# A change to a kernel

A Trainium2 kernel in raw Bass. Each change is traced through the code before it is run; then its result is given, and at the end why.

## The inputs

From the reference program:

~~~python
D_MODEL = 1024
BATCH = 1
SEQ = 512
DEPTH = 2
N_EVEN = (DEPTH + 1) // 2
N_ODD = DEPTH // 2
MEM_LEN = 256
NORM_EPS = 1e-6
MLA_HEADS = 8
MLA_NOPE = 64
MLA_ROPE = 32
MLA_QK = MLA_NOPE + MLA_ROPE
MLA_V = 64
MLA_Q_RANK = 384
MLA_KV_RANK = 256
ROPE_BASE = 10000.0
Q_BLOCK = 128
RW_HEADS = 8
RW_HEAD = 64
RW_DIM = RW_HEADS * RW_HEAD
RW_DECAY_LORA = 64
RW_AAA_LORA = 64
RW_GATE_LORA = 128
RW_LN_EPS = 64e-5
MLA_IN = MLA_Q_RANK + MLA_KV_RANK + MLA_ROPE
RW_IN = 3 * RW_DIM + RW_DECAY_LORA + RW_AAA_LORA + RW_GATE_LORA
EVEN_IN = MLA_IN + RW_IN
EVEN_MIX = MLA_HEADS * MLA_V + RW_DIM
SSM_INNER = 2 * D_MODEL
SSM_HEAD = 64
SSM_HEADS = SSM_INNER // SSM_HEAD
SSM_GROUPS = 4
SSM_STATE = 128
SSM_CONV = 4
SSM_CHUNK = 256
SSM_CONV_DIM = SSM_INNER + 2 * SSM_GROUPS * SSM_STATE
ODD_IN = SSM_INNER + SSM_CONV_DIM + SSM_HEADS
X_HEADS = 4
X_HEAD = 128
X_DIM = X_HEADS * X_HEAD
FFN_HIDDEN = -((-8 * D_MODEL) // (3 * 256)) * 256
CHUNK = 64
HEAD_DIM = 64
H_SPARSE = 8
def setup_inputs(seed=0):
    out = dict(first_inputs(seed))
    for name, value in second_inputs(seed + 1).items():
        if name != "x":
            out[name + "_2"] = value
    return out
def setup_inputs(seed=0):
    import zlib
    import numpy as np
    out = dict(_drawn_inputs(seed))
    spreads = {}
    factors = {'mla_q_norm': 6.497,
     'mla_kv_norm': 4.877,
     'mla_q_hnorm': 6.539,
     'mla_k_hnorm': 7.034,
     'rw_a0': 2.773,
     'rw_ln_b': 4.328,
     'ssm_conv_b': 2.854,
     'xa_norm_x': 6.011,
     'xa_norm_mem': 4.43,
     'xa_q_hnorm': 6.008,
     'xa_k_hnorm': 6.376,
     'mod_b_2': 4.435,
     'norm1_g_2': 7.006,
     'norm2_g_2': 5.481,
     'forget_bias_2': 2.905,
     'conv_b_2': 8.0,
     'final_g_2': 2.729}
    for name, (base, spread) in spreads.items():
        noise = np.random.default_rng([zlib.crc32(name.encode()), seed]).standard_normal(out[name].shape)
        drawn = base * np.exp(spread * noise) if base else spread * noise
        out[name] = jnp.asarray(drawn.astype(out[name].dtype))
    for name, factor in factors.items():
        out[name] = (out[name] * factor).astype(out[name].dtype)
    return out
~~~

## The kernel

This version passes the check below. Parts that the changes do not touch are left out, as marked.

~~~python
from contextlib import ExitStack
import numpy as np
import concourse.bass as bass
from concourse import mybir
F32 = mybir.dt.float32
F32R = mybir.dt.float32r
I32 = mybir.dt.int32
ALU = mybir.AluOpType
ACT = mybir.ActivationFunctionType
AX = mybir.AxisListType.X
ds = bass.ds
P = 128
S = 512
ST = S // P
# ... lines 15 to 20 left out
H_MLA, NOPE, ROPE, V_MLA = 8, 64, 32, 64
# ... lines 22 to 28 left out
INNER, GROUPS, STATE, SSM_H, CONV = 2048, 4, 128, 32, 4
XBC = INNER + 2 * GROUPS * STATE
# ... lines 31 to 41 left out
A_WORK = A_CONST + 5760
# ... lines 43 to 48 left out
    def __init__(self, W, widths, col0=0, pair=0, tokens=0, parts=None):
        self.KT = W.shape[0] // P
        self.view = W.rearrange("(t p) n -> p t n", p=P)
        self.widths, self.tokens = list(widths), tokens
        self.parts = []
        at = col0
# ... lines 55 to 70 left out
        self.eng, self.sem, self.base, self.n = eng, sem, 0, 0
# ... lines 72 to 79 left out
class K:
# ... lines 81 to 88 left out
        self.W = ctx.enter_context(nc.sbuf_tensor("work", [P, A_END - A_WORK], F32))
        assert nc.sbuf_base == work + 4 * (A_END - A_WORK)
        self.PS = ctx.enter_context(nc.psum_tensor("banks", [P, 8, 512], F32))
# ... lines 92 to 95 left out
        self.X = self.view(A_X, 8, 512)
# ... lines 97 to 100 left out
        self.at = 0
    def view(self, off, *dims):
        n = int(np.prod(dims))
        if off < A_WORK:
            assert off + n <= A_WORK, (off, dims)
            return self.shaped(self.A[:, off:off + n], dims)
        assert off + n <= A_END, (off, dims)
        return self.shaped(self.W[:, off - A_WORK:off - A_WORK + n], dims)
    def split_view(self, off, *dims):
        n = int(np.prod(dims))
        if (off, n) not in self.aliases:
            assert off + n <= (A_WORK if off < A_WORK else A_END), (off, dims)
            self.aliases[off, n] = self.nc.alloc_sbuf_tensor_at(f"split_{off}_{n}", [P, n], F32R,
                                                                offset=self.work_base + 4 * (off - A_WORK))
        return self.shaped(self.aliases[off, n][:, 0:n], dims)
# ... lines 116 to 178 left out
    def signals(self, n):
        out, self.free = self.free[:n], self.free[n:]
        return out if n > 1 else out[0]
class Stream:
# ... lines 183 to 194 left out
        first = jobs[0][0].slice0
# ... lines 196 to 214 left out
    def weights(self, s, half):
# ... lines 216 to 304 left out
        link = Link(dve, self.step)
# ... lines 306 to 340 left out
    flush, rate, after = None, 2, None
    def of(self, stream, job):
        self.stream, self.job = stream, job
    def signals(self, st):
        self.freed = st.signals(1)
# ... lines 346 to 364 left out
    def __init__(self, dst, after=None, flush=None, side=None, spreads=None):
        self.dst, self.after, self.flush, self.side, self.spreads = dst, after, flush, side, spreads
    def signals(self, st):
        self.freed = st.signals(1)
        if self.side:
            self.side.signals(st)
# ... lines 371 to 388 left out
    def __init__(self, T, src, hi, lo, after=None):
        self.T, self.src, self.hi, self.lo, self.after = T, src, hi, lo, after
    def signals(self, st):
        self.rounded, self.halved = st.signals(2)
# ... lines 393 to 411 left out
        self.k, self.T, self.src, self.gain, self.shift, self.turn = k, T, src, gain, shift, 0
# ... lines 413 to 420 left out
    def signals(self, st):
        (self.squared, self.summed, self.averaged, self.rooted, self.laid, self.spread, self.scaled, self.rounded,
         self.halved) = st.signals(9)
    def follow(self, norm, turn):
        self.turn = turn
# ... lines 426 to 435 left out
        self.bank = bank
# ... lines 437 to 504 left out
    def signals(self, st):
        self.rms.signals(st)
# ... lines 507 to 519 left out
        self.k, self.rms, self.gate, self.after, self.flush, self.rms_later = k, rms, gate, after, flush, rms_later
        self.ahead, self.rider = ahead, rider
    def signals(self, st):
        self.added = st.signals(1)
        if self.rms:
            self.rms.signals(st)
# ... lines 526 to 588 left out
        self.W = k.dram["mod_w_2"][l].rearrange("(t p) n -> p t n", p=P)
    def signals(self, st):
        self.first_loaded, self.second_loaded, self.first_used, self.summed, self.made, self.added = st.signals(6)
# ... lines 592 to 664 left out
class Forget:
# ... lines 666 to 672 left out
    def signals(self, st):
        self.step, self.ready, self.bent, self.summed, self.staged, self.turned, self.rounded, self.done = st.signals(8)
# ... lines 675 to 691 left out
        self.link = link = Link(dve, self.step)
# ... lines 693 to 706 left out
        for first in (0, self.LOW):
# ... lines 708 to 710 left out
    def turn(self, pe, bank):
# ... lines 712 to 730 left out
    def __init__(self, k, heads, scale, work_at, hi, lo, dk, dv, key_tiles, ready, masked=False, idle_first=0):
        self.idle_first = idle_first
        self.k, self.heads, self.scale, self.hi, self.lo, self.ready = k, heads, scale, hi, lo, ready
        self.dk, self.dv, self.key_tiles, self.masked = dk, dv, key_tiles, masked
# ... lines 735 to 741 left out
        self.end = take.at
    def signals(self, st):
        (self.q_turned, self.q_ready, self.k_turned, self.k_ready, self.scored, self.peaked, self.exped, self.p_turned,
         self.p_taken, self.mixed, self.out_done, self.o_turned, self.o_rounded, self.o_ready, self.step) = st.signals(15)
# ... lines 746 to 916 left out
    def out(self, dve, link, u):
        h, t = divmod(u, ST)
        p, part = divmod(h, self.per)
        if t == 0 and part == 0 and p >= 2:
            dve.wait_ge(self.o_turned, p - 1)
        dve.wait_ge(self.mixed, u + 1)
        link.wait()
        dve.tensor_scalar(self.out_tiles[p % 2][:, t, part * self.dv:(part + 1) * self.dv],
                          self.bank(self.OB[u % 2])[:, 0:self.dv], self.inv[:, u % 8:u % 8 + 1], None,
                          ALU.mult).then_inc(self.out_done, 1)
# ... lines 927 to 930 left out
        H, link = len(self.heads), Link(dve, self.step)
# ... lines 932 to 956 left out
        self.k, self.heads, self.scale, self.hi, self.lo, self.aside = k, heads, scale, hi, lo, aside
        self.dk = self.dv = HD
        self.key_tiles, self.masked, self.per = (lambda t: t + 1), True, 2
        self.units = len(heads) * ST
        tiles = [k.split_view(at, S) for at in split_at]
        self.qs, self.kh, self.kl = tiles[0:2], tiles[2:4], tiles[4:6]
# ... lines 963 to 967 left out
    def signals(self, st):
        super().signals(st)
        self.q_rounded, self.k_rounded, self.q_staged, self.k_staged = st.signals(4)
# ... lines 971 to 1019 left out
        bank, q = self.bank(self.SB[u % 2])[:, 0:n], slice(t * P, (t + 1) * P)
# ... lines 1021 to 1059 left out
    def __init__(self, k, hid_hi, hid_lo, sg_at, rider, rider0, after=None, flush=None):
        self.k, self.hi, self.lo, self.after, self.flush = k, hid_hi, hid_lo, after, flush
        self.sg = k.view(sg_at, 4, S)
        self.rider, self.rider0 = rider, rider0
    def signals(self, st):
        self.bent, self.gated, self.made, self.rounded, self.halved = st.signals(5)
        if self.rider0 == 0:
            self.rider.signals(st)
# ... lines 1068 to 1115 left out
    def __init__(self, k, l, tile0, hid_hi, hid_lo, cv_at, sg_at, after=None, flush=None):
        self.k, self.l, self.tile0, self.hi, self.lo, self.after, self.flush = k, l, tile0, hid_hi, hid_lo, after, flush
        self.cv, self.sg = k.view(cv_at, 4, S), k.view(sg_at, 2, S)
    def signals(self, st):
        self.begun, self.tapped, self.bent, self.made, self.rounded, self.halved = st.signals(6)
# ... lines 1121 to 1179 left out
    def __init__(self, k, xbc, sg_at, after=None, flush=None, tile0=0, before=None):
        self.tile0, self.before = tile0, before
        self.k, self.xbc, self.sg, self.after, self.flush = k, xbc, k.view(sg_at, 4, S), after, flush
    def signals(self, st):
        self.begun, self.tapped, self.bent, self.made = st.signals(4)
# ... lines 1185 to 1236 left out
    def __init__(self, k, y, sg_at, norms, after=None, flush=None):
        self.k, self.y, self.sg, self.norms, self.after, self.flush = k, y, k.view(sg_at, 4, S), norms, after, flush
    def signals(self, st):
        self.bent, self.gated, self.made = st.signals(3)
        self.norms[0].signals(st)
        for turn, norm in enumerate(self.norms):
            norm.follow(self.norms[0], turn)
# ... lines 1244 to 1293 left out
    def __init__(self, G, after=None, flush=None):
        self.G, self.after, self.flush = G, after, flush
    def signals(self, st):
        self.gated = st.signals(1)
# ... lines 1298 to 1307 left out
    def __init__(self, G, first, hi, lo, after=None, flush=None):
        self.G, self.first, self.hi, self.lo, self.after, self.flush = G, first, hi, lo, after, flush
    def signals(self, st):
        self.gated, self.made, self.rounded, self.halved = st.signals(4)
# ... lines 1312 to 1352 left out
    link(dve.scalar_tensor_tensor(out=t, in0=v, scalar=-0.5, in1=r, op0=ALU.mult, op1=ALU.mult))
    link(dve.tensor_tensor(t, t, r, ALU.mult))
    link(dve.scalar_tensor_tensor(out=r, in0=t, scalar=1.5, in1=r, op0=ALU.add, op1=ALU.mult))
def norm(k, src, T, group, dst, sq, n_sq, ones, dim, eps=EPS, width=S, gain=None, shift=None, r=None, eps_op=ALU.add):
    assert shift is None
    nc, PS = k.nc, k.PS
# ... lines 1359 to 1408 left out
def setup(k):
    nc, dram, PS = k.nc, k.dram, k.PS
    k.ident, k.ones = k.const(P), k.const(P)
# ... lines 1412 to 1452 left out
    k.pick, k.spread = k.const(ROW), k.const(P)
    k.mu_kept, k.ka_kept = k.const(14), k.const(RT)
    picks = k.view(at_tile(50), P)
# ... lines 1456 to 1458 left out
    at = A_WORK + n_tiles * P + ST * D
    pos_i = [k.view(at + ST * i, ST) for i in range(2)]
    freq = [k.view(at + 8, ROPE // 2), k.view(at + 8 + ROPE // 2, 8)]
    ang, turn, red = ([k.view(at + 64 + (2 * i + n) * ST * (ROPE // 2), ST * (ROPE // 2)) for n in range(2)]
                      for i in range(3))
    ROWS, N_DMA = [], 0
    with k.stage() as st:
# ... lines 1466 to 1544 left out
        def _(pe):
# ... lines 1546 to 1563 left out
            pe.transpose(PS[:, n % 4, 0:P], picks, k.ident).then_inc(turned, 1)
# ... lines 1565 to 1569 left out
        def _(dve):
# ... lines 1571 to 1578 left out
            dve.tensor_copy(k.pick, picks[:, 0:ROW]).then_inc(picked, 1)
            dve.wait_ge(placed, 32)
            for n, (theta, half) in enumerate(((10000.0, ROPE // 2), (500000.0, 8))):
                if n == 1:
                    for f in range(DT):
                        dve.wait_ge(turned, f + 1)
                        dve.tensor_copy(k.X[:, f, :], PS[:, f % 4, :]).then_inc(taken, 1)
# ... lines 1586 to 1651 left out
    def __init__(self, k, at=A_WORK):
        self.k, self.at = k, at
# ... lines 1654 to 1667 left out
        at, self.half = self.half + S // 2, None
        return self.k.view(at, a, b)
class MemHalves:
# ... lines 1671 to 1675 left out
    def signals(self, st):
        self.scaled, self.rounded, self.halved = st.signals(3)
    def more(self, block):
        pass
    def scalar(self, act, q, c):
        for _ in range(self.idle):
            yield
        for t in range(DT):
            act.wait_ge(self.scaled, t + 1)
            act.activation(self.hi(t), self.tmp[:, t % 3, :], ACT.Copy).then_inc(self.rounded, 1)
            yield
    def vector(self, dve, link, q, c):
        for _ in range(self.idle):
            yield
        for t in range(DT + 1):
            if t < DT:
                if t >= 3:
                    dve.wait_ge(self.halved, t - 2)
                dve.tensor_scalar(self.tmp[:, t % 3, :], self.k.memT[:, t, :], col(self.k, f"xa_norm_mem{self.l}", t), None,
                                  ALU.mult).then_inc(self.scaled, 1)
            if t >= 1:
                dve.wait_ge(self.rounded, t)
                dve.tensor_tensor(self.lo(t - 1), self.tmp[:, (t - 1) % 3, :], self.hi(t - 1),
                                  ALU.subtract).then_inc(self.halved, 1)
# ... lines 1700 to 1711 left out
    def signals(self, st):
        self.averaged, self.rooted, self.normed = st.signals(3)
# ... lines 1714 to 1734 left out
def cross_attention(k, plan, l, name, out_halves, opening, squares_at, rows_at, spare_at, halves_at, mem_at, mem_halves_at,
# ... lines 1736 to 1751 left out
    heads = [Head(q[:, :, n * X_HD:(n + 1) * X_HD], kv[:, :, n * X_HD:(n + 1) * X_HD],
                  lambda c, n=n: kv[:, c, 512 + n * X_HD:512 + (n + 1) * X_HD], None, n) for n in range(X_H)]
# ... lines 1754 to 1762 left out
    if l == 0:
        rms_next = x_norm(k, lambda t: col(k, "od_norm", t), odd_halves(k), dst=k.H)
        xbc = k.view(A_WORK, XBC // P, S)
        h = rms_next.hi, rms_next.lo
        dt, tmp, cum = odd_steps(k)
        mixed = Mixed(k, xbc, SCRATCH_AT + 7 * S, after=rms_next, flush=0)
# ... lines 1769 to 1780 left out
SCRATCH_AT = SG_AT + 4 * S
# ... lines 1782 to 1819 left out
    W, rw0 = d["ev_w_in"][0], Q_RANK + KV_RANK + ROPE
# ... lines 1821 to 1832 left out
    W = at_tile
# ... lines 1834 to 1852 left out
    heads = [Head(q[:, :, n * QK:(n + 1) * QK], kk[:, :, n * QK:(n + 1) * QK],
                  lambda t, n=n: v[:, t, n * V_MLA:(n + 1) * V_MLA], lambda t: k.causal[:, S - (t + 1) * P:S], n)
             for n in range(H_MLA)]
# ... lines 1856 to 1877 left out
class Latents(Finish):
    def __init__(self, k, c, rope, k_rope, after, q_norm, kv_norm, memory):
        self.k, self.c, self.rope, self.k_rope, self.after, self.memory = k, c, rope, k_rope, after, memory
        self.q_norm, self.kv_norm = q_norm, kv_norm
    def signals(self, st):
        self.freed, self.rope_taken, self.rope_turned, self.rope_ready = st.signals(4)
        self.q_norm.signals(st)
        self.kv_norm.signals(st)
    def await_free(self, eng, c):
        eng.wait_ge(self.freed, c + 1)
        if c == 1:
            eng.wait_ge(self.kv_norm.scaled, 2)
            eng.wait_ge(self.rope_ready, 1)
    def tensor(self, pe, c, t):
# ... lines 1892 to 1895 left out
        if c == 1 and t == 2:
            pe.wait_ge(self.memory.scaled, DT // 2)
# ... lines 1898 to 1907 left out
    def sum_kv(self, pe):
        pe.wait_ge(self.q_norm.scaled, 3)
# ... lines 1910 to 1913 left out
    def scalar(self, act, q, c):
        norm, first = (self.q_norm, 0) if c == 0 else (self.kv_norm, 3)
# ... lines 1916 to 1921 left out
        if c == 0:
            self.stream.await_tile(act, q, 3)
            act.activation(self.rope, self.stream.bank(q, 3)[0:ROPE, :], ACT.Copy).then_inc(self.rope_taken, 1)
# ... lines 1925 to 1942 left out
    def signals(self, st):
        self.squared = st.signals(1)
# ... lines 1945 to 1960 left out
class KeysValues(Finish):
# ... lines 1962 to 1965 left out
    def signals(self, st):
        self.taken, self.squared = st.signals(2)
    def await_free(self, eng, c):
        eng.wait_ge(self.taken, 4 * c + 4)
    def scalar(self, act, q, c):
        heads = slice(4 * c, 4 * c + 4)
        for t in range(ST):
# ... lines 1973 to 1975 left out
            act.activation(self.v[:, t, heads, :], bank[:, :, NOPE:], ACT.Copy).then_inc(self.taken, 1)
# ... lines 1977 to 1986 left out
class MemNorm:
# ... lines 1988 to 1996 left out
    def signals(self, st):
        self.turned, self.squared, self.summed, self.averaged, self.rooted, self.laid, self.spread, self.scaled = st.signals(8)
    def pair(self, i):
# ... lines 2000 to 2018 left out
    def spread_roots(self, pe):
        rows = self.k.PS[:, 6, MEM:2 * MEM]
        for m in range(MT):
            pe.wait_ge(self.laid, m + 1)
# ... lines 2023 to 2039 left out
    def vector(self, dve, link):
# ... lines 2041 to 2047 left out
        for m in range(MT):
            dve.tensor_scalar(self.diagonal[:, m, :], k.ident, self.root[:, m:m + 1], None, ALU.mult).then_inc(self.laid, 1)
# ... lines 2050 to 2053 left out
        for i in range(4):
            v = k.memT[:, 2 * i:2 * i + 2, :]
            dve.tensor_tensor(v, v, rows, ALU.mult).then_inc(self.scaled, 1)
            if i % 2:
                yield
class HeadPrep:
# ... lines 2060 to 2068 left out
    def signals(self, st):
        self.memory.signals(st)
        self.rope_spread, self.reduced, self.averaged, self.logged, self.rooted, self.normed = st.signals(6)
    def more(self, block):
        pass
    def scalar(self, act, q, c):
        yield from self.memory.scalar(act)
        for n in range(2):
# ... lines 2077 to 2081 left out
            act.activation(self.root[:, n, :], self.root[:, n, :], ACT.Exp, scale=-0.5).then_inc(self.rooted, 1)
# ... lines 2083 to 2124 left out
    def signals(self, st):
        self.begun, self.shifted = st.signals(2)
# ... lines 2127 to 2157 left out
class RwkvPrep:
# ... lines 2159 to 2163 left out
        def signals(self, st):
            pass
# ... lines 2166 to 2183 left out
    def signals(self, st):
        (self.loaded, self.squared, self.summed, self.averaged, self.logged, self.rooted, self.refined, self.made, self.taken,
         self.scanned, self.less, self.mixed, self.used, self.spread, self.placed, self.bonus_made, self.bonus_summed,
         self.bonus_taken, self.first_e, self.second_e, self.third_e, self.g_made) = st.signals(22)
# ... lines 2188 to 2227 left out
    def directions(self, act):
        d = self.k.dram
        act.dma_start(self.weights[0:64, :], d["rw_w2"][0]).then_inc(self.loaded, 16)
        act.dma_start(self.weights[64:128, :], d["rw_a2"][0]).then_inc(self.loaded, 16)
# ... lines 2232 to 2238 left out
    def scalar(self, act, q, c):
# ... lines 2240 to 2250 left out
        act.activation(self.root, self.t, ACT.Exp, scale=-0.5).then_inc(self.rooted, 1)
# ... lines 2252 to 2254 left out
        for t in range(RT):
            if t >= 2:
                act.wait_ge(self.used, t - 1)
            act.activation(self.mixes[t % 2], self.a[:, t, :], ACT.Identity, scale=col(k, "rw_k_a", t),
                           bias=k.ka_kept[:, t:t + 1]).then_inc(self.mixed, 1)
        yield
        for t in range(RT):
            act.wait_ge(self.less, t + 1)
            act.activation(self.lw[:, t, :], self.lw[:, t, :], ACT.Exp, scale=-self.E05).then_inc(self.third_e, 1)
            if t % 2:
                yield
        for n, t in enumerate((0, 3, 1, 2)):
# ... lines 2267 to 2270 left out
            act.activation(self.e[t], self.c[:, t, :], ACT.Exp, scale=-self.E05).then_inc(self.first_e, 1)
            act.wait_ge(self.first_e, n + 1)
            act.activation(self.c[:, t, :], self.c[:, t, :], ACT.Exp, scale=self.E05).then_inc(self.second_e, 1)
# ... lines 2274 to 2284 left out
    def vector(self, dve, link, _q, _c):
# ... lines 2286 to 2292 left out
        for t in range(RT):
            dve.wait_ge(self.taken, t + 1)
            dve.tensor_tensor_scan(self.c[:, t, :], self.mixes[0], self.lw[:, t, :], 0.0, ALU.mult, ALU.add).then_inc(self.scanned, 1)
            if t >= 1:
                dve.wait_ge(self.scanned, t)
                dve.tensor_tensor(self.lw[:, t - 1, :], self.c[:, t - 1, :], self.lw[:, t - 1, :],
                                  ALU.subtract).then_inc(self.less, 1)
# ... lines 2300 to 2302 left out
        dve.tensor_tensor(self.lw[:, RT - 1, :], self.c[:, RT - 1, :], self.lw[:, RT - 1, :], ALU.subtract).then_inc(self.less, 1)
# ... lines 2304 to 2307 left out
        for t in range(RT):
            dve.wait_ge(self.mixed, t + 1)
# ... lines 2310 to 2348 left out
class RwkvOut:
# ... lines 2350 to 2354 left out
    def signals(self, st):
        (self.summed, self.centered, self.squared, self.var_summed, self.averaged, self.logged, self.rooted, self.refined,
         self.bonus_spread, self.bonus_used, self.spread, self.ready, self.rounded, self.halved) = st.signals(14)
# ... lines 2358 to 2391 left out
    def scalar(self, act, q, c):
# ... lines 2393 to 2398 left out
        act.activation(self.root, self.t, ACT.Exp, scale=-0.5).then_inc(self.rooted, 1)
# ... lines 2400 to 2402 left out
        for t in range(RT):
            act.wait_ge(self.ready, t + 1)
            act.activation(self.hi(t), self.y[:, t, :], ACT.Copy).then_inc(self.rounded, 1)
            yield
    def vector(self, dve, link, q, c):
# ... lines 2408 to 2425 left out
        def rest(t):
            dve.wait_ge(self.rounded, t + 1)
            dve.tensor_tensor(self.lo(t), y[:, t, :], self.hi(t), ALU.subtract).then_inc(self.halved, 1)
# ... lines 2429 to 2439 left out
def recurrence(k, ka, kb, kk, kr, kv, lam, y, places, both):
# ... lines 2441 to 2510 left out
    def masked(m, n=P):
# ... lines 2512 to 2515 left out
    with k.stage() as st:
        made, shaped, copied, laid, zeroed, cleared, laid_beside, laid_first = st.signals(8)
        def need(eng, c, names, sem, name):
            eng.wait_ge(sem, names.index((name, c)) + 1)
        def clear(eng, v):
            eng.wait_ge(cleared, [i for i, z in enumerate(zeros_pool) if z is v][0] + 1)
# ... lines 2522 to 2540 left out
        def _(pe):
# ... lines 2542 to 2586 left out
            def weights(c, x):
# ... lines 2588 to 2703 left out
        def _(act):
# ... lines 2705 to 2707 left out
            def copy(c, name, dst, at, n):
                need(act, c, made_list, made, name)
                order.append((name, c))
                act.activation(dst, bank(at)[:, :, 0:n], ACT.Copy).then_inc(copied, 1)
            def spread(c, n, x):
# ... lines 2713 to 2718 left out
                act.activation(PAIR[x][:, :, FIRST], out[:, :, FIRST], ACT.Copy).then_inc(copied, 1)
# ... lines 2720 to 2722 left out
                act.activation(AT[x][i][LAST, :, LAST], out[LAST, :, FIRST], ACT.Copy).then_inc(copied, 1)
# ... lines 2724 to 2748 left out
        def _(dve):
# ... lines 2750 to 2762 left out
            def spread(c, n, x):
# ... lines 2764 to 2767 left out
                ins.then_inc(laid, 1)
# ... lines 2769 to 2824 left out
            def out(c, x):
                at = c * 2 * CH + x * CH
                wait(c, f"YF{x}")
                shape(c, f"YF{x}", dve.tensor_scalar(y[:, :, at:at + CH], bank(4 * x + 3, CH), 1.0, None, ALU.mult))
# ... lines 2829 to 2896 left out
class Steps(Finish):
# ... lines 2898 to 2901 left out
    def signals(self, st):
        self.freed, self.begun, self.bent = st.signals(3)
    def scalar(self, act, q, c):
        yield
        yield
        for n, function in enumerate((ACT.Exp, ACT.Ln)):
            act.wait_ge(self.begun, n + 1)
            act.activation(self.tmp, self.tmp, function).then_inc(self.bent, 1)
            yield
            yield
    def vector(self, dve, link, q, c):
        k, dt, tmp, cum = self.k, self.dt, self.tmp, self.cum
        self.stream.await_tile(dve, q, 0)
        dve.tensor_scalar(dt, self.stream.bank(q, 0)[0:SSM_H, :], k.dt_bias[0:SSM_H, :], None, ALU.add).then_inc(self.freed, 1)
# ... lines 2916 to 2920 left out
        dve.wait_ge(self.bent, 1)
        dve.tensor_scalar(tmp, tmp, 1.0, None, ALU.add).then_inc(self.begun, 1)
        yield
        dve.wait_ge(self.bent, 2)
# ... lines 2925 to 2930 left out
        mask, parts, ident, picks = self.spread_with
# ... lines 2932 to 2941 left out
        for i in range(3):
            dve.tensor_scalar(picks[i * 32:i * 32 + 32, :], k.ident[0:SSM_H, 0:SSM_H], 1.0, None, ALU.mult)
        dve.tensor_scalar(ident, k.ident, 1.0, None, ALU.mult)
        dve.tensor_scalar(mask, k.upper.unsqueeze(1).to_broadcast([P, ST, P]), 1.0, -NEG, ALU.subtract, ALU.mult)
# ... lines 2946 to 2948 left out
def odd_spread(k):
    return (k.split_view(at_tile(41), ST, P), k.split_view(at_tile(40), S), k.split_view(at_tile(42), P),
            k.split_view(at_tile(42) + P, SSM_H))
def odd(k, plan):
    state_space(k)
    W = at_tile
    xbc = k.view(A_WORK, XBC // P, S)
    halves = odd_halves(k)
    split = Halves(DT, lambda t: k.H[:, t, :], *halves)
    his, lo = [k.split_view(at, 8, S) for at in (A_H, W(40))], k.split_view(A_WORK, INNER // P, S)
    y = (lambda t: his[t // 8][:, t % 8, :]), (lambda t: lo[:, t, :])
    def norm(g):
        return Rms(k, 4, lambda t: xbc[:, 4 * g + t, :], lambda t: col(k, "ssm_gnorm", 4 * g + t),
                   (lambda t: y[0](4 * g + t), lambda t: y[1](4 * g + t)), W(20), 4, W(48), lambda t: xbc[:, 4 * g + t, :], 4,
                   INNER // GROUPS)
    gated = SiluNormed(k, xbc, W(16), [norm(g) for g in range(GROUPS)], after=split)
    cross_attention(k, plan, 1, "od_out", y, split, W(24), W(48), W(28), W(50), W(58), W(32),
                    ahead=[(plan["od_z"], gated, *halves)], after=gated)
def state_space(k):
    nc, PS = k.nc, k.PS
    W = at_tile
    HG, NH, PAIRS = SSM_H // GROUPS, SSM_H, SSM_H // 2
    xbc = k.view(W(0), XBC // P, S)
    dt, _, cum = odd_steps(k)
    xt = [k.view(W(24 + 4 * i), ST, S) for i in range(2)]
    cb = [k.view(W(32 + i), S) for i in range(2)]
    dec = [k.view(W(34 + i), S) for i in range(4)]
    b_tok = k.view(W(38), 3, P)
# ... lines 2977 to 2994 stand in the diff
            turns_of.setdefault(n, []).append((kind, g, c, len(order), count[kind]))
            order.append((kind, count[kind]))
        for t in range(ST):
            plan_aux(-1, "X", 0, t)
        plan_aux(-1, "B", 0, 0)
        plan_aux(-1, "CB", 0, 0)
        for g in range(GROUPS):
# ... lines 3002 to 3024 stand in the diff
        def _(pe):
            def aux(kind, g, c, n, i):
                bank = PS[:, AUX[n % 3], :]
                if n >= 3:
                    before, j = order[n - 3]
                    pe.wait_ge(kinds[before][1], j)
                if kind == "X":
                    for t in range(4):
                        m = pe.transpose(bank[:, t * P:(t + 1) * P], xbc[:, 4 * g + t, c * P:(c + 1) * P], k.ident)
                elif kind == "B":
                    for t in range(3):
                        m = pe.transpose(bank[:, t * P:(t + 1) * P], xbc[:, 16 + g, t * P:(t + 1) * P], k.ident)
                elif kind == "CB":
                    for t in range(ST):
                        m = pe.matmul(bank[:, t * P:(t + 1) * P], xbc[:, 16 + g, t * P:(t + 1) * P], c_tile(g, t), start=True,
                                      stop=True)
                elif kind == "ST":
# ... lines 3042 to 3050 stand in the diff
                    pe.wait_ge(decayed, n - 1)
                pe.matmul(PS[:, n % 2, :], picks[0:96, n:n + 1].to_broadcast([96, P]), parts[0:96, :], start=True, stop=False)
                pe.matmul(PS[:, n % 2, :], ident, mask.rearrange("p t n -> p (t n)"), start=False, stop=True).then_inc(spread, 1)
            def mix(n):
                q, half = n // 2, slice(n % 2 * 64, n % 2 * 64 + 64)
                at = n % HG * 64
                if n % 2 == 0 and q >= 3:
                    pe.wait_ge(finished, q - 2)
# ... lines 3059 to 3073 stand in the diff
                                     k.ident[0:SSM_H, 0:SSM_H])
                m.then_inc(scanned, 1)
            spread_sums(0)
            spread_sums(1)
            for piece in turns_of[-1]:
                aux(*piece)
                if piece[3] == 0:
                    pe.wait_ge(prepared, 1)
                    pe.matmul(PS[:, 2, 0:P], ends, small[:, 1, :], start=True, stop=True).then_inc(ended, 1)
            for n in range(NH):
                if n + 2 < NH:
                    spread_sums(n + 2)
# ... lines 3086 to 3093 stand in the diff
                bank = PS[:, AUX[n % 3], :]
                if kind == "B":
                    act.wait_ge(b_turned, i)
                    if g >= 1:
                        act.wait_ge(grown, 3 * g)
                    act.activation(b_tok.rearrange("p t n -> p (t n)"), bank[:, 0:3 * P], ACT.Copy).then_inc(b_taken, 1)
                elif kind == "CB":
                    act.wait_ge(cb_made, i)
                    if g >= 2:
                        act.wait_ge(masked, (g - 1) * HG)
                    act.activation(cb[g % 2], bank, ACT.Copy).then_inc(cb_taken, 1)
# ... lines 3105 to 3111 stand in the diff
                act.wait_ge(spread, n + 1)
                if n >= 4:
                    act.wait_ge(mixed, n - 3)
                for t in range(ST):
                    at = slice(t * P, (t + 1) * P)
                    ins = act.activation(dec[n % 4][:, at], PS[:, n % 2, at], ACT.Exp, bias=cum_tok[:, t * SSM_H + n:t * SSM_H + n + 1])
# ... lines 3118 to 3131 stand in the diff
        def _(pool):
            for g in range(GROUPS):
                for c in range(3):
                    pool.wait_ge(x_taken, ST * g + c + 1)
                    if g >= 1:
                        pool.wait_ge(grown, 3 * (g - 1) + c + 1)
                    if g == 0 and c == 0:
                        pool.wait_ge(bowed, 1)
                    pool.tensor_tensor(heads(xw[:, c, :], HG), heads(xt[g % 2][:, c, :], HG), of_group(to_end, c, g),
                                       ALU.mult).then_inc(weighed, 1)
                for c in range(2):
                    pool.wait_ge(stated, 3 * g + c + 1)
                    dst = faded if c == 0 else mid
                    if g >= 1:
# ... lines 3146 to 3151 stand in the diff
            def aux(kind, g, c, n, i):
                bank = PS[:, AUX[n % 3], :]
                if kind == "X":
                    dve.wait_ge(x_turned, i)
                    if g >= 2:
                        dve.wait_ge(mixed, (g - 1) * HG)
                        dve.wait_ge(weighed, 3 * (g - 1))
                    dve.tensor_tensor(heads(xt[g % 2][:, c, :], HG), heads(bank, HG), of_group(dt_tok, c, g),
                                      ALU.mult).then_inc(x_taken, 1)
                elif kind == "ST" and c > 0:
# ... lines 3162 to 3186 stand in the diff
            dve.wait_ge(scanned, 2)
            dve.tensor_scalar(cum_tok, PS[:, 4, 0:P], -1.0, None, ALU.mult).then_inc(prepared, 1)
            dve.wait_ge(step, 1)
            link.n = 1
            first = turns_of[-1]
            for piece in first[0:3]:
                aux(*piece)
# ... lines 3194 to 3201 stand in the diff
                if n + 1 < NH:
# ... lines 3203 to 3213 stand in the diff
    plan[f"gate{l}"] = Job(d["w_in_2"][l], [512] * 3 + [256] * 2, col0=N_TOK)
    plan[f"ba{l}"] = Job(d["w_branch_a_2"][l], [512] * 2)
    plan[f"bb{l}"] = Job(d["w_branch_b_2"][l], [512] * 2)
    plan[f"wout{l}"] = Job(d["w_out_2"][l], X_WIDTHS)
    add_ffn(plan, f"conv{l}", d["w_up_2"][l], d["w_down_2"][l])
# ... lines 3219 to 3240 left out
    def signals(self, st):
        pass
# ... lines 3243 to 3296 left out
class IndexScores:
# ... lines 3298 to 3308 left out
    def signals(self, st):
        self.doubled, self.turned, self.k_up, self.q_up, self.scored, self.bent, self.added, self.ready = st.signals(8)
# ... lines 3311 to 3323 left out
    def after_slice(self, pe, t):
# ... lines 3325 to 3335 left out
        if t == self.LAST:
            pe.wait_ge(self.bent, len(self.UNITS))
            return
        for n, h, q in self.batch(t):
            if n < len(self.BANK):
                pe.wait_ge(self.q_up, n + 1)
            else:
                pe.wait_ge(self.bent, n - len(self.BANK) + 1)
# ... lines 3344 to 3346 left out
    def take_q(self, act, i):
        act.wait_ge(self.turned, i + 2)
        act.activation(self.qT[i], self.bank(i), ACT.Copy).then_inc(self.q_up, 1)
    def scalar(self, act, q, c):
# ... lines 3351 to 3354 left out
        for t in range(1, self.LAST):
            for n, h, q in self.batch(t):
                act.wait_ge(self.scored, n + 1)
                if n >= 4:
                    act.wait_ge(self.added, n - 3)
                act.activation(self.rel[q][:, 0:(q + 1) * P], self.bank(n)[:, 0:(q + 1) * P], ACT.Relu,
                               scale=HD ** -0.5).then_inc(self.bent, 1)
            if t == self.LAST - 1:
                act.wait_ge(self.added, len(self.UNITS))
# ... lines 3364 to 3370 left out
    def vector(self, dve, link, q, c):
# ... lines 3372 to 3375 left out
        for n, (h, t) in enumerate(self.UNITS):
            dve.wait_ge(self.bent, n + 1)
            seen = self.score[:, t, 0:(t + 1) * P]
            dve.scalar_tensor_tensor(out=seen, in0=self.rel[t][:, 0:(t + 1) * P],
                                     scalar=self.T[:, t, OFF_WI + h:OFF_WI + h + 1], in1=seen, op0=ALU.mult,
                                     op1=ALU.add).then_inc(self.added, 1)
        if self.gains_of is not None:
            gains(dve, link, self.k, self.gains_of)
        dve.wait_ge(self.added, len(self.UNITS))
# ... lines 3385 to 3388 left out
    def signals(self, st):
        pass
# ... lines 3391 to 3403 left out
    def signals(self, st):
        pass
# ... lines 3406 to 3451 left out
class Out:
# ... lines 3453 to 3455 left out
    def signals(self, st):
        self.turned, self.taken, self.stored = st.signals(3)
# ... lines 3458 to 3465 left out
    def tensor(self, pe):
        for f in range(DT):
            pe.wait_ge(self.rms.scaled, f + 1)
# ... lines 3469 to 3473 left out
    def scalar(self, act, q, c):
        for f in range(DT):
            act.wait_ge(self.turned, f + 1)
            act.activation(self.y[:, :, f * P:(f + 1) * P], self.bank(f).rearrange("p (t n) -> p t n", n=P),
                           ACT.Copy).then_inc(self.taken, 1)
# ... lines 3479 to 3499 left out
~~~

## The check

Each version is built for the chip and then run in the instruction-level simulator with its race detector on. The run must end, and the outputs must be finite and agree with the reference within bounds. A version can fail by a data race, a semaphore race, a deadlock, NaN or inf, wrong values, a read of memory that it has not written, or a refusal by the build. The simulator fills memory that was never written with NaN and refuses most reads of bytes that still belong to an earlier tile. The race detector takes semaphore waits and drains, with what follows from them, as order. Queue order serves between TensorE's matmuls and transposes, except in the row-tile case below; on another engine it does not order a compute instruction's write after an earlier compute instruction's read, whatever the distance. It also counts as data races, when nothing orders them, two engines on one PSUM bank and 32-partition quadrant, reads included; two matmuls from different row tiles of one tiling mode into one bank and quadrant; and two Pool instructions in which different Q7 cores both read or both write the same 16 partitions, the cores being counted from each operand's start partition. A wait on an engine's compute instruction covers its earlier compute instructions. Most reads of SBUF or PSUM bytes last written under another tensor's name are refused, padding included.

## Change 1, to the kernel above

~~~diff
--- before.py
+++ after.py
@@ -2977,18 +2977,22 @@
     ends = k.view(W(38) + 3 * P, P)
     xw, state = k.view(W(50), 3, S), k.view(W(43), 3, S)
     faded, mid = k.view(W(46), S), k.view(W(39), S)
-    between = k.view(W(47), 3, S)
+    between = k.view(W(47), 4, 3 * P)
+    since, since_parts = k.view(W(58), 3 * P)[0:SSM_H, :], k.split_view(W(57), 3 * P)
+    since_low, since_rounded = k.view(W(54) + 544, 3 * P)[0:SSM_H, :], k.split_view(W(54) + 928, 3 * P)[0:SSM_H, :]
+    pairs = [k.split_view(at, HG, 64) for at in (W(53), W(59))]
     mask, parts, ident, picks = odd_spread(k)
     small = k.view(W(54), 3, P)
     dt_tok, cum_tok, end = (small[:, i, :] for i in range(3))
-    weights = k.view(W(55), 8 * SSM_H)
-    to_end, since, fade = weights[:, 0:96], weights[:, 96:192], weights[:, 192:256]
-    AUX = (5, 6, 7)
+    weights = k.view(W(55), 5 * SSM_H)
+    to_end, fade = weights[:, 0:96], weights[:, 96:160]
+    AUX, LAY = (5, 6, 7), (0, 1)
     with k.stage() as st:
         (step, prepared, bowed, scanned, ended, x_turned, x_taken, b_turned, b_taken, cb_made, cb_taken, weighed, grown, stated,
-         passed, mixed_in, scaled, spread, decayed, masked, mixed, finished, bent) = st.signals(23)
+         passed, mixed_in, scaled, sinced, raised, paired, laid, spread, decayed, masked, mixed, finished,
+         added) = st.signals(27)
         turns_of, kinds = {}, {"X": (x_turned, x_taken), "B": (b_turned, b_taken), "CB": (cb_made, cb_taken), "ST": (grown, stated),
-                               "IN": (mixed_in, scaled)}
+                               "SP": (sinced, scaled), "IN": (mixed_in, scaled)}
         order, count = [], {}
         def plan_aux(n, kind, g, c):
             count[kind] = count.get(kind, 0) + 1
@@ -3002,23 +3006,24 @@
             n = g * HG
             plan_aux(n, "ST", g, 0)
             plan_aux(n + 1, "ST", g, 1)
-            plan_aux(n + 1, "IN", g, 1)
             plan_aux(n + 2, "ST", g, 2)
-            plan_aux(n + 3, "IN", g, 2)
-            plan_aux(n + 4, "IN", g, 3)
+            for i, turn in enumerate((3, 4, 6, 7)):
+                plan_aux(n + turn, "SP", g, i)
+                plan_aux(n + turn, "IN", g, i)
             if g + 1 < GROUPS:
                 for t in range(ST):
                     plan_aux(n + (4 if t == 0 else 5), "X", g + 1, t)
                 plan_aux(n + 6, "B", g + 1, 0)
                 plan_aux(n + 6, "CB", g + 1, 0)
-        pairs_after = {g * HG + e: qs for g in range(GROUPS)
-                       for e, qs in ((4, (4 * g, 4 * g + 1)), (5, (4 * g + 2,)), (7, (4 * g + 3,)))}
         def y_bank(q):
             return PS[:, 2 + q % 3, :]
         def heads(v, h):
             return v.rearrange("p (h d) -> p h d", d=64)
         def of_group(v, c, g):
             return v[:, c * SSM_H + g * HG:c * SSM_H + (g + 1) * HG].unsqueeze(2).to_broadcast([P, HG, 64])
+        def add_states(eng, q):
+            late = xbc[:, q, P:S]
+            return eng.tensor_tensor(late, late, between[:, q % 4, :], ALU.add)
         def c_tile(g, c):
             return xbc[:, 20 + g, c * P:(c + 1) * P]
         @st.block.tensor
@@ -3042,9 +3047,16 @@
                     pe.wait_ge(b_taken, g + 1)
                     pe.wait_ge(weighed, 3 * g + c + 1)
                     m = pe.matmul(bank, b_tok[:, c, :], xw[:, c, :], start=True, stop=True)
+                elif kind == "SP":
+                    pe.wait_ge(laid, 1)
+                    pe.wait_ge(paired, g + 1)
+                    pair = pairs[g % 2][0:96, 2 * c:2 * c + 2, :].rearrange("p h d -> p (h d)")
+                    m = pe.matmul(bank[:, 0:3 * P], pair, since_parts[0:96, :], start=True, stop=True)
                 else:
-                    pe.wait_ge(stated, 3 * g + c)
-                    m = pe.matmul(bank, c_tile(g, c), state[:, c - 1, :], start=True, stop=True)
+                    pe.wait_ge(stated, 3 * g + 3)
+                    for t in range(3):
+                        m = pe.matmul(bank[:, t * P:(t + 1) * P], state[:, t, c * P:(c + 1) * P], c_tile(g, t + 1),
+                                      start=True, stop=True)
                 m.then_inc(kinds[kind][0], 1)
             def spread_sums(n):
                 if n >= 2:
@@ -3059,15 +3071,8 @@
                 pe.wait_ge(masked, n + 1)
                 for t in range(ST):
                     m = pe.matmul(y_bank(q)[half, t * P:(t + 1) * P], xt[n // HG % 2][:, t, at:at + 64],
-                                  dec[n % 4][:, t * P:(t + 1) * P], start=t == 0, stop=False)
+                                  dec[n % 4][:, t * P:(t + 1) * P], start=t == 0, stop=t == ST - 1)
                 m.then_inc(mixed, 1)
-            def add_between(q):
-                g = q // 4
-                pe.wait_ge(scaled, 3 * g + 3)
-                for c in range(1, ST):
-                    m = pe.matmul(y_bank(q)[:, c * P:(c + 1) * P], between[:, c - 1, q % 4 * P:(q % 4 + 1) * P], k.ident,
-                                  start=False, stop=c == ST - 1)
-                m.then_inc(bent, 1)
             for i, src in enumerate((dt, cum)):
                 for t in range(ST):
                     m = pe.transpose(PS[:, 3 + i, t * SSM_H:(t + 1) * SSM_H], src[0:SSM_H, t * P:(t + 1) * P],
@@ -3086,8 +3091,6 @@
                 for piece in turns_of.get(n, ()):
                     aux(*piece)
                 mix(n)
-                for q in pairs_after.get(n, ()):
-                    add_between(q)
         @st.block.scalar
         def _(act):
             def aux(kind, g, c, n, i):
@@ -3105,7 +3108,7 @@
                 elif kind == "ST" and c == 0:
                     act.wait_ge(grown, i)
                     if g >= 1:
-                        act.wait_ge(mixed_in, 3 * g)
+                        act.wait_ge(mixed_in, 4 * g)
                         act.wait_ge(passed, 2 * g)
                     act.activation(state[:, 0, :], bank, ACT.Copy).then_inc(stated, 1)
             def decays(n):
@@ -3118,14 +3121,24 @@
                 ins.then_inc(decayed, 1)
             act.wait_ge(prepared, 1)
             decays(0)
+            def lay_pairs(g):
+                if g >= 2:
+                    act.wait_ge(sinced, 4 * (g - 1))
+                ones = picks[0:96, g * HG:(g + 1) * HG].unsqueeze(2).to_broadcast([96, HG, 64])
+                act.activation(pairs[g % 2][0:96, :, :], ones, ACT.Copy).then_inc(paired, 1)
             act.wait_ge(prepared, 2)
             act.activation(weights, weights, ACT.Exp).then_inc(bowed, 1)
             for piece in turns_of[-1]:
                 aux(*piece)
             decays(1)
+            lay_pairs(0)
+            act.wait_ge(prepared, 3)
+            act.activation(since, since, ACT.Exp).then_inc(raised, 1)
             for n in range(NH):
                 if n + 2 < NH:
                     decays(n + 2)
+                if n % HG == 0 and n:
+                    lay_pairs(n // HG)
                 for piece in turns_of.get(n, ()):
                     aux(*piece)
         @st.block.gpsimd
@@ -3146,6 +3159,10 @@
                         pool.wait_ge(stated, 3 * (g - 1) + c + 2)
                     pool.tensor_tensor(heads(dst, HG), heads(state[:, c, :], HG), of_group(fade, c, g),
                                        ALU.mult).then_inc(passed, 1)
+                for q in range(4 * (g - 1), 4 * g) if g >= 1 else ():
+                    pool.wait_ge(scaled, q + 1)
+                    pool.wait_ge(finished, q + 1)
+                    add_states(pool, q).then_inc(added, 1)
         @st.block.vector
         def _(dve):
             link = Link(dve, step)
@@ -3162,25 +3179,34 @@
                     dve.wait_ge(grown, i)
                     dve.wait_ge(passed, 2 * g + c)
                     if g >= 1:
-                        dve.wait_ge(mixed_in, 3 * g)
+                        dve.wait_ge(mixed_in, 4 * g)
                     dve.tensor_tensor(state[:, c, :], bank, (faded, mid)[c - 1], ALU.add).then_inc(stated, 1)
                 elif kind == "IN":
+                    dve.wait_ge(sinced, i)
                     dve.wait_ge(mixed_in, i)
-                    if g == 0 and c == 1:
-                        dve.wait_ge(bowed, 1)
                     if g >= 1:
-                        dve.wait_ge(bent, 4 * g)
-                    dve.tensor_tensor(heads(between[:, c - 1, :], HG), heads(bank, HG), of_group(since, c - 1, g),
-                                      ALU.mult).then_inc(scaled, 1)
+                        dve.wait_ge(added, 4 * (g - 1) + c + 1)
+                    factors = PS[:, AUX[(n - 1) % 3], 0:3 * P]
+                    dve.tensor_tensor(between[:, c, :], bank[:, 0:3 * P], factors, ALU.mult).then_inc(scaled, 1)
             def mask_head(n):
                 dve.wait_ge(decayed, n + 1)
                 dve.wait_ge(cb_taken, n // HG + 1)
                 dve.tensor_tensor(dec[n % 4], dec[n % 4], cb[n // HG % 2], ALU.mult).then_inc(masked, 1)
             def out(q):
-                dve.wait_ge(bent, q + 1)
+                dve.wait_ge(mixed, 2 * q + 2)
                 y = xbc[:, q, :]
                 dve.scalar_tensor_tensor(out=y, in0=y, scalar=k.dcol[:, q:q + 1], in1=y_bank(q), op0=ALU.mult,
                                          op1=ALU.add).then_inc(finished, 1)
+            def lay_since(n):
+                if n == 0:
+                    dve.wait_ge(raised, 1)
+                    link(dve.tensor_scalar(since_parts[0:32, :], since, 1.0, None, ALU.mult))
+                    link(dve.tensor_tensor(since_low, since, since_parts[0:32, :], ALU.subtract))
+                    link(dve.tensor_scalar(since_rounded, since_low, 1.0, None, ALU.mult))
+                else:
+                    dve.tensor_scalar(since_parts[32:64, :], since_low, 1.0, None, ALU.mult)
+                    link(dve.tensor_tensor(since_low, since_low, since_rounded, ALU.subtract))
+                    dve.tensor_scalar(since_parts[64:96, :], since_low, 1.0, None, ALU.mult).then_inc(laid, 1)
             dve.tensor_copy(ends, k.ident[:, P - 1:P].to_broadcast([P, P]))
             dve.wait_ge(scanned, 1)
             dve.tensor_copy(dt_tok, PS[:, 3, 0:P]).then_inc(step, 1)
@@ -3194,8 +3220,10 @@
             dve.wait_ge(ended, 1)
             link(dve.tensor_copy(end, PS[:, 2, 0:P]))
             dve.tensor_tensor(to_end, cum_tok[:, 0:96], end[:, 0:96], ALU.subtract)
-            dve.tensor_tensor(since, end[:, 0:96], cum_tok[:, 32:128], ALU.subtract)
             dve.tensor_tensor(fade, end[:, 0:64], end[:, 32:96], ALU.subtract).then_inc(prepared, 1)
+            starts = cum[0:SSM_H, P - 1:S - 1].rearrange("p (t n) -> p t n", n=P)[:, :, 0:1]
+            dve.tensor_tensor(since.rearrange("p (t n) -> p t n", n=P), cum[0:SSM_H, P:S].rearrange("p (t n) -> p t n", n=P),
+                              starts.to_broadcast([SSM_H, 3, P]), ALU.subtract).then_inc(prepared, 1)
             aux(*first[3])
             mask_head(0)
             for n in range(NH):
@@ -3203,11 +3231,16 @@
                     mask_head(n + 1)
                 for piece in turns_of.get(n, ()):
                     aux(*piece)
-                for q in pairs_after.get(n - 1, ()):
-                    out(q)
+                if n % 2 == 0 and n:
+                    out(n // 2 - 1)
+                if n in LAY:
+                    lay_since(n)
             gains(dve, link, k, 0)
-            for q in pairs_after[NH - 1]:
-                out(q)
+            out(PAIRS - 1)
+            for q in range(PAIRS - 4, PAIRS):
+                dve.wait_ge(scaled, q + 1)
+                dve.wait_ge(finished, q + 1)
+                add_states(dve, q)
 def add_second(plan, d, l):
     if l == 0:
         add_tokens(plan, d, 0)
~~~

### Trace

1. Hunks in order.
- Buffers: `between` becomes 4×384 at W(47). New are `since` at W(58), `since_parts` at W(57), `since_low` at W(54)+544, `since_rounded` at W(54)+928, and `pairs` at W(53) and W(59). `weights` shrinks to 160 columns at W(55), with `to_end` 0:96 and `fade` 96:160.
- Signals: 27 instead of 23. `bent` goes; `sinced, raised, paired, laid, added` come.
- Plan: SP and IN alternate on turns 3, 4, 6, 7. `pairs_after` goes, `add_states` comes.
- PE: SP matmuls, IN as three matmuls, `stop=t == ST - 1` in `mix`, `add_between` gone.
- ACT: `mixed_in` wait 4*g, `lay_pairs`, Exp of `since`.
- Pool: adds of group g-1.
- DVE: the IN product of two PSUM banks, `out` waiting on `mixed`, `lay_since`, `since` from `cum`, adds for the last four q.

2. AUX bank rotation. SP takes order position n and IN takes n+1, adjacent in one turn. PE frees a bank by `pe.wait_ge(kinds[before][1], j)`, and both kinds map to `scaled`, with equal counts. The single IN product reads both banks and increments `scaled` once, so SP number j and IN number j are both freed by scaled=j. DVE waits `sinced` i and `mixed_in` i. `AUX[(n - 1) % 3]` is the SP bank. This rotation is ordered.

3. Shapes. The SP stationary is `pair` [96,128], heads 8g+2c and 8g+2c+1, and the moving operand is [96,384]. Output is [128,384]. For IN, `state[:, t, c*P:(c+1)*P]` is [128 states, 128 channels] and `c_tile(g, t + 1)` is [128 states, 128 tokens], giving channels by tokens. That matches `xbc[:, q, P:S]` with q=4g+c. The old product read `end - cum_tok` with cum_tok = -cum, which is cum minus the chunk start. The new `starts` picks columns 127, 255, 383. The same quantity results.

4. y banks. `mix` waits `finished, q - 2` from q=3. DVE calls out(0) at n=2 and out(q) at n=2q+2, out(15) at the end. PE at n=6 needs finished 1, met at DVE n=2. At n=30, q=15 needs 13, given by out(12) at n=26. The mixed wait 2q+2 covers both halves. No cycle.

5. Pool adds. At g=1, q=0..3 wait scaled 1..4 and finished 1..4; out(3) falls at DVE n=8. DVE's IN at g=1, c=0 (n=11) waits added 1. At g=3, c=3 it waits added 12, and Pool makes 12 in total. DVE adds 12..15 itself, after its own `finished` and `scaled` waits. The passes before the adds need stated 3g+1 and 3g+2, made on turns 8g and 8g+1. No deadlock.

6. State reuse. ACT and DVE wait `mixed_in, 4 * g` before rewriting state for group g, and four INs per group each increment once. `lay_pairs(g)` for g≥2 waits sinced 4(g-1), so SPs through group g-2 (count 4(g-1)) are done with that slot. Covered.

7. `dve.tensor_tensor(between[:, c, :], bank[:, 0:3 * P], factors, ALU.mult)` has both tensor inputs in PSUM. The Trainium skill's PSUM page says VectorE may take at most one tensor input from PSUM; given two, the second is read as zeros with no error. On the chip every late-chunk state term would become zero. The statement names no build refusal, so whether this build or simulator objects is not printed. This is a serious fault, of uncertain form.

8. Space, tile by tile. Do neighbours show the stride of W? xbc at W(0) holds 24 tiles of 512 and `xt` begins at W(24), each taking 4*512 for 4 indices. `dec` uses W(34+i) for S each, and `state` W(43) with 3*S ends at `faded` W(46). The stride is 512 floats there. `between` 4*384 = 1536 ends at W(50). `xw` ends at W(53), and `pairs[0]` fills W(53). `small` is W(54)+0..384.

9. Now `weights`: W(55) is W(54)+512, so it covers +512..+672. `since_low` covers +544..+928, rows 0:32. Overlap: +544..+672, which is weights columns 32:160, rows 0:32. That is `to_end` for c=1 and c=2 and the whole of `fade`. The offset 544 equals 384+160, as if `weights` followed `small` directly. The definition of `at_tile` is left out, but the 512 stride follows from the placements in step 8. `since_rounded` at +928..+1312 misses `weights` and ends before W(57).

10. Who reads those bytes, and when? Pool at g=0 reads `of_group(to_end, c, g)` for c=1 at columns 32:40 and c=2 at 64:72, then `of_group(fade, c, g)`. Groups 1 to 3 read further columns. DVE writes `since_low` in `lay_since(0)` at n=0: `link(dve.tensor_tensor(since_low, since, since_parts[0:32, :], ALU.subtract))`.

11. Is that write ordered after Pool's reads? Before it DVE waits `raised` 1, `decayed`, `cb_taken` and its own link. ACT's path to `raised` covers `prepared`, `bowed`, B and CB pieces, decays(0), decays(1), and `paired`. None waits on `weighed` or `passed`. The turn n=0 piece is ST with c=0, which DVE skips. PE waits `weighed` for ST at n=0, but DVE does not wait on `grown` until n=1. So Pool's `weighed` instructions for g=0, and its first `fade` read, are unordered with DVE's write. Bytes and rows are the same. This is a data race on every schedule, and later groups would also read residuals in place of the exponentials.

12. Remaining `lay_since` places. `since_parts[32:64]` takes one input from rows 0:32, and the two-input forms use rows 0:32 for both inputs, so quadrants agree. PE waits `laid`, whose last increment covers earlier DVE writes. The n=1 write of `since_low` repeats the overlap.

13. Weighing. The overlap of `since_low` with `to_end` and `fade` gives an unordered DVE write against Pool reads early in the state-space stage, before the first IN product. The two-PSUM product is a second fault; it would come first only if the build rejects it, which no printed rule says, and its zeros would show as wrong values at the end. The forecast is a data race.

Verdict before the run: it fails with a data race (chance of passing: 6 in 100).

### Result

The version was refused by the build.

~~~text
AssertionError: tensor_tensor: in0 and in1 cannot both be in PSUM; an instruction reads at most one non-scalar input from PSUM (copy one to SBUF first)
  line 2953, in odd: state_space(k)
  line 3166, in state_space: @st.block.vector
  line 3233, in _: aux(*piece)
  line 3190, in aux: dve.tensor_tensor(between[:, c, :], bank[:, 0:3 * P], factors, ALU.mult).then_inc(scaled, 1)
~~~

## Trying a fix

Step 7 found it: the message's `in0` and `in1` are `bank[:, 0:3 * P]` and `factors`, at line 3190. A repair must bring one to SBUF; `between[:, c, :]` is already free then and needs no new space. Step 9's overlap and two other slips are mended too.

~~~diff
--- before.py
+++ after.py
@@ -2985,5 +2985,5 @@
     small = k.view(W(54), 3, P)
     dt_tok, cum_tok, end = (small[:, i, :] for i in range(3))
-    weights = k.view(W(55), 5 * SSM_H)
+    weights = k.view(W(54) + 3 * P, 5 * SSM_H)
     to_end, fade = weights[:, 0:96], weights[:, 96:160]
     AUX, LAY = (5, 6, 7), (0, 1)
@@ -3011,9 +3011,10 @@
                 plan_aux(n + turn, "SP", g, i)
                 plan_aux(n + turn, "IN", g, i)
-            if g + 1 < GROUPS:
-                for t in range(ST):
-                    plan_aux(n + (4 if t == 0 else 5), "X", g + 1, t)
-                plan_aux(n + 6, "B", g + 1, 0)
-                plan_aux(n + 6, "CB", g + 1, 0)
+                if g + 1 < GROUPS and turn == 4:
+                    for t in range(ST):
+                        plan_aux(n + (4 if t == 0 else 5), "X", g + 1, t)
+                if g + 1 < GROUPS and turn == 6:
+                    plan_aux(n + 6, "B", g + 1, 0)
+                    plan_aux(n + 6, "CB", g + 1, 0)
         def y_bank(q):
             return PS[:, 2 + q % 3, :]
@@ -3188,5 +3189,6 @@
                         dve.wait_ge(added, 4 * (g - 1) + c + 1)
                     factors = PS[:, AUX[(n - 1) % 3], 0:3 * P]
-                    dve.tensor_tensor(between[:, c, :], bank[:, 0:3 * P], factors, ALU.mult).then_inc(scaled, 1)
+                    link(dve.tensor_copy(between[:, c, :], factors))
+                    dve.tensor_tensor(between[:, c, :], bank[:, 0:3 * P], between[:, c, :], ALU.mult).then_inc(scaled, 1)
             def mask_head(n):
                 dve.wait_ge(decayed, n + 1)
@@ -3205,5 +3207,5 @@
                     link(dve.tensor_scalar(since_rounded, since_low, 1.0, None, ALU.mult))
                 else:
-                    dve.tensor_scalar(since_parts[32:64, :], since_low, 1.0, None, ALU.mult)
+                    link(dve.tensor_scalar(since_parts[32:64, :], since_low, 1.0, None, ALU.mult))
                     link(dve.tensor_tensor(since_low, since_low, since_rounded, ALU.subtract))
                     dve.tensor_scalar(since_parts[64:96, :], since_low, 1.0, None, ALU.mult).then_inc(laid, 1)
~~~

The linked copy leaves one PSUM input, and `scaled` still frees both banks. Planned out of turn order, X on turn 4 waited for `scaled` 3 from turn 6, a deadlock; planning now follows the turns. `weights` at +384..+544 ends where `since_low` starts. A link orders the `since_parts[32:64]` read before `since_low` is rewritten. The risk is the left-out placement of `cum` and whatever else lies in W(53) to W(59); a pass is likelier than not. Chance of passing: 75 in 100.

The patched version passed the check.

The run confirms that the four edits together pass; the patched version was not run on a chip. The linked copy cures the fault, putting the second factor in SBUF with its order kept, at the price of one more DVE instruction per product. ACT could make that copy instead. The moved `weights`, the new plan order and the link on `since_parts[32:64]` were not run alone. By the check's rule queue order on VectorE does not order the rewrite of `since_low` after that earlier read; the last link does.

## Why change 1 failed

The deciding rule is VectorE's limit of one tensor input from PSUM, which the Trainium skill's PSUM page gives and the build enforces while the vector block is traced, so no wait, value or address is exercised. Before the change the IN product met it: `bank` lay in PSUM, but its other factor was `of_group(since, c - 1, g)`, a slice of `weights` in SBUF.

On a chip. The build refuses this version, so no program exists and nothing reaches a chip.

The trace in hindsight. Step 7 found the line and the rule but treated a build refusal as unknown, and step 13 ranked the `since_low` race first. A flat operand limit that the build enforces, visible in one instruction, is met before anything that needs a run.

Step 12 passed over the unlinked read of `since_low` before its rewrite, which queue order on VectorE does not order.

The overlap of steps 9 to 11 stands by the printed offsets and the stride of 512 that step 8 infers, `at_tile` being left out (not run); the patched version lacks it, with `weights` at `W(54) + 3 * P`.

Step 2's "This rotation is ordered" and step 5's "No deadlock" are false for the failing version. Counted from 0 within group 0, the first X is place 11 and waits on place 8, the IN with c=2. PE issues that X on turn 4 and that IN on turn 6, so PE would wait for a piece it has not issued (not run). The patched version plans X after turn 4's IN and B and CB after turn 6's, in issue order.

To carry over. When a VectorE product is rewritten to take a second factor straight from a matmul, check which memory each tensor input lies in, and rank a breach of the one-PSUM-input limit ahead of any race. When pieces rotate over banks by plan number, check that no piece waits for one that is issued after it.
